# A change to a kernel

A Trainium2 kernel in raw Bass. Each change is traced through the code before it is run; then its result is given, and at the end why.

## The inputs

From the reference program:

~~~python
D_MODEL = 2048
BATCH = 1
SEQ = 256
DEPTH = 1
DEC_BATCH = 8
DEC_SEQ = 1
PAST_LEN = 2048
PAGE_SIZE = 128
POOL_WIDTH = D_MODEL // 2
POOL_WINDOWS = (2, 4, 8, 16)
N_POOL_GROUPS = len(POOL_WINDOWS)
POOL_GROUP = POOL_WIDTH // N_POOL_GROUPS
POOL_HIST = max(POOL_WINDOWS) - 1
CONV_WIDTH = D_MODEL // 2
CONV_K = 3
CONV_HIST = CONV_K - 1
D_FF = 4 * D_MODEL
IN_WIDTH = POOL_WIDTH + 3 * CONV_WIDTH + 2 * D_MODEL
N_ADA = 6
ALPHA = (2 * DEPTH) ** 0.25
BETA = (8 * DEPTH) ** -0.25
LN_EPS = 1e-5
kernel_name = "gated_pool_shortconv_deepnorm_adaln_step"
_drawn_inputs = setup_inputs
def setup_inputs(seed: int = 0) -> dict:
    key = jax.random.key(seed)
    ks = jax.random.split(key, 32)
    f32 = jnp.float32
    def nrm(k, shape, s):
        return jax.random.normal(k, shape, f32) * s
    d = {}
    d["x_prompt"] = nrm(ks[0], (BATCH, SEQ, D_MODEL), 1.0)
    d["x_sample"] = nrm(ks[1], (DEC_BATCH, DEC_SEQ, D_MODEL), 1.0)
    d["state_pool"] = nrm(ks[2], (DEPTH, DEC_BATCH, POOL_HIST, POOL_WIDTH), 1.0)
    d["state_conv"] = nrm(ks[3], (DEPTH, DEC_BATCH, CONV_HIST, CONV_WIDTH), 1.0)
    d["c_prompt"] = nrm(ks[4], (BATCH, D_MODEL), 1.0)
    d["c_sample"] = nrm(ks[5], (DEC_BATCH, D_MODEL), 1.0)
    d["w_ada"] = nrm(ks[6], (DEPTH, D_MODEL, N_ADA * D_MODEL), 0.3 * D_MODEL ** -0.5)
    d["b_ada"] = nrm(ks[7], (DEPTH, N_ADA * D_MODEL), 0.02)
    d["w_in"] = nrm(ks[8], (DEPTH, D_MODEL, IN_WIDTH), D_MODEL ** -0.5)
    d["pool_grp_w"] = nrm(ks[9], (DEPTH, N_POOL_GROUPS, POOL_GROUP, POOL_GROUP), POOL_GROUP ** -0.5)
    d["pool_scale"] = 1.0 + nrm(ks[10], (DEPTH, POOL_WIDTH), 0.1)
    d["conv_w"] = nrm(ks[11], (DEPTH, CONV_K, CONV_WIDTH), CONV_K ** -0.5)
    d["w_pool_up"] = nrm(ks[12], (DEPTH, POOL_WIDTH, D_MODEL), POOL_WIDTH ** -0.5)
    d["w_conv_up"] = nrm(ks[13], (DEPTH, CONV_WIDTH, D_MODEL), CONV_WIDTH ** -0.5)
    d["w_o"] = nrm(ks[14], (DEPTH, D_MODEL, D_MODEL), BETA * D_MODEL ** -0.5)
    d["ln1_g"] = 1.0 + nrm(ks[15], (DEPTH, D_MODEL), 0.05)
    d["ln1_b"] = nrm(ks[16], (DEPTH, D_MODEL), 0.02)
    d["w_ff1"] = nrm(ks[17], (DEPTH, D_MODEL, D_FF), D_MODEL ** -0.5)
    d["b_ff1"] = nrm(ks[18], (DEPTH, D_FF), 0.02)
    d["w_ff2"] = nrm(ks[19], (DEPTH, D_FF, D_MODEL), BETA * D_FF ** -0.5)
    d["b_ff2"] = nrm(ks[20], (DEPTH, D_MODEL), 0.02)
    d["ln2_g"] = 1.0 + nrm(ks[21], (DEPTH, D_MODEL), 0.05)
    d["ln2_b"] = nrm(ks[22], (DEPTH, D_MODEL), 0.02)
    return d
def setup_inputs(seed=0):
    import zlib
    import numpy as np
    out = dict(_drawn_inputs(seed))
    spreads = {}
    factors = {'pool_scale': 7.652, 'ln1_b': 2.88, 'b_ff1': 8.0, 'b_ff2': 8.0, 'ln2_b': 2.831}
    for name, (base, spread) in spreads.items():
        noise = np.random.default_rng([zlib.crc32(name.encode()), seed]).standard_normal(out[name].shape)
        drawn = base * np.exp(spread * noise) if base else spread * noise
        out[name] = __import__('jax').numpy.asarray(drawn.astype(out[name].dtype))
    for name, factor in factors.items():
        out[name] = (out[name] * factor).astype(out[name].dtype)
    return out
~~~

## The kernel

This version passes the check below. Parts that the changes do not touch are left out, as marked.

~~~python
from contextlib import ExitStack
import concourse.bass as bass
from concourse import mybir
F32 = mybir.dt.float32
F32R = mybir.dt.float32r
ALU = mybir.AluOpType
ACT = mybir.ActivationFunctionType
ds = bass.ds
P = 128
D = 2048
PROMPT = 256
NS = 8
TOK = PROMPT + NS
SEQS = 1 + NS
NT = D // P
# ... lines 16 to 23 left out
KC = 4
UC = 512
MT = UC // P
# ... lines 27 to 29 left out
BANKS = 4
AR = 2
ADA_UNITS = D // P // KC
GW = 512
PAIRS = 4
HU = 7
HW = 2 * UC
# ... lines 37 to 59 left out
X_FIRST = 2
V_PS, S_PS = 192, 336
SH1, SC1, GA1, SH2, SC2, GA2 = (NT * i for i in range(6))
SECTIONS = (GA1, SH2, SC2, GA2)
BLOCK = 32
C_AT = SEQS
GAP_ADA = 12
GAP_HELD = 5
GAP_FIRST, GAP_NEXT = 2, (5, 3, 2)
U2_ALL = KC + 3
LN_D = 3 + MT
C_ID, C_SEL = 0, 128
C_FIX = C_SEL + GROUP * SEQS
C_HIST = C_FIX + 64
C_ALL = C_HIST + 4 * NS
POOL_HI, POOL_LO, WIN, CONV_HI, MIX_LO = 0, 8, 16, 16, 24
Z, XC, BC, CC = 0, 8, 16, 24
MIX_HI, H_LO = 16, 16
V_AT = 32
def build_layer(nc, a, o):
    with ExitStack() as ctx:
        def sb(name, shape, dt=F32):
            return ctx.enter_context(nc.sbuf_tensor(name, shape, dt))
# ... lines 83 to 86 left out
        def sem(name):
            return ctx.enter_context(nc.semaphore(name))
# ... lines 89 to 96 left out
        Uf = sb("Uf", [P, 2 * NT, TOK])
        U = overlay("U", [P, 2 * NT, TOK], F32R, at_u)
# ... lines 99 to 102 left out
        PB = sb("PB", [P, 2 * NT, TOK])
        H = overlay("H", [P, 2 * NT, TOK], F32R, at_p)
# ... lines 105 to 108 left out
        ada = sb("ada", [P, 6 * NT, SEQS])
        at_c = here()
        c_t = sb("c_t", [P, NT, C_AT + 32])
        at_row = here()
        ada_row = sb("ada_row", [P, UC])
        cst = sb("cst", [P, C_ALL])
# ... lines 115 to 119 left out
        ident = cst[:, C_ID:C_ID + P]
# ... lines 121 to 131 left out
        first_ada = [[eight_tiles(PB, 8 * u) for u in range(ADA_UNITS)],
# ... lines 133 to 153 left out
        banks = ctx.enter_context(nc.psum_tensor("main", [P, BANKS, 512], F32))
        bank = [banks[:, i, :] for i in range(BANKS)]
        ps_ada = ctx.enter_context(nc.psum_tensor("ps_ada", [P, 512], F32))
        ps_adat = ctx.enter_context(nc.psum_tensor("ps_adat", [P, 512], F32))
        ps_a = ctx.enter_context(nc.psum_tensor("ps_a", [P, 512], F32))
        ps_b = ctx.enter_context(nc.psum_tensor("ps_b", [P, 512], F32))
        raw_landed = [sem(f"raw_landed{i}") for i in range(RAW)]
        ada_landed = [sem(f"ada_landed{i}") for i in range(AR)]
        quad_landed = [sem(f"quad_landed{i}") for i in range(AR)]
        first_landed = [sem(f"first_landed{i}") for i in range(2 * ADA_UNITS)]
        gap_landed = [sem(f"gap_landed{i}") for i in range(GAP_ADA)]
# ... lines 165 to 176 stand in the diff
        psum_free = sem("psum_free")
        ada_used = sem("ada_used")
        row_copied = sem("row_copied")
        adat_ready = sem("adat_ready")
        ada_ready = sem("ada_ready")
        section_ready = sem("section_ready")
        c_t_psum, c_t_ready = sem("c_t_psum"), sem("c_t_ready")
        vec_psum, vec_ready = sem("vec_psum"), sem("vec_ready")
        hist_psum, hist_copied, hist_ready = sem("hist_psum"), sem("hist_copied"), sem("hist_ready")
        more_vec_landed, more_x_landed = sem("more_vec_landed"), sem("more_x_landed")
        x_psum, x_ready = sem("x_psum"), sem("x_ready")
        zeroed = sem("zeroed")
        u_ready = sem("u_ready")
# ... lines 190 to 222 left out
        w_half = a["w_in"][0].rearrange("(h c p) n -> h p c n", c=2, p=P)
# ... lines 224 to 231 left out
        ps_scale = bank[2]
# ... lines 233 to 264 left out
        def _(sp):
            def load_main(s, n, src, size=US):
                sp.wait_ge(unit_split, slot_free(n))
                chunks = size // src.shape[-1]
                dst = raw[:, s, 0:size].rearrange("p (c n) -> p c n", c=chunks)
                sp.dma_start(dst, src).then_inc(raw_landed[s], 16)
            def load_ada(b, u, col):
                s = u % AR
                sp.wait_ge(ada_used, slot_free(ADA_UNITS * (b - 2) + u))
                sp.dma_start(ada_u[:, s], w_ada[u][:, :, ds(col, UC)]).then_inc(ada_landed[s], 16)
# ... lines 275 to 277 left out
            def load_quad(q, i, units):
                b, n0, spare = q * 4 + i, q * 16, 40 - q * 16
                for u in units:
                    if u < AR:
                        sp.wait_ge(ada_used, slot_free(ADA_UNITS * (b - 2) + u))
                        dst, landing = ada_raw[:, u, :], ada_landed[u]
                    else:
                        sp.wait_ge(part_done, done(n0 - 1))
                        sp.wait_ge(ada_used, slot_free(ADA_UNITS * (b - 2) + u - AR))
                        dst = quad_slot(spare, u - AR)
                        landing = quad_landed[u - AR]
                    if i < 2:
                        col = ((SH1, SC1)[i] + q * 4 + 4) * P
                        sp.dma_start(by_chunk(dst), w_ada[u][:, :, col:col + UC]).then_inc(landing, 16)
                    else:
                        k = (q - 1) * 8 + (i - 2) * 4 + u
                        sp.dma_start(dst, section_rows(k, GA1)).then_inc(landing, 16)
# ... lines 295 to 297 left out
            def load_section_pair(b, j, k0, section):
                for u in range(j + 1 - AR, j + 1):
                    s = u % AR
                    sp.wait_ge(ada_used, slot_free(ADA_UNITS * (b - 2) + u))
                    sp.dma_start(ada_raw[:, s, :], section_rows(k0 + u, section)).then_inc(ada_landed[s], 16)
            def load_first(b, u):
                for h, tile in enumerate((SH1, SC1)):
                    col = (tile + 2 * b) * P
                    sp.dma_start(first_ada[b][u][:, :, h * 2 * P:(h + 1) * 2 * P],
                                 w_ada[u][:, :, col:col + 2 * P]).then_inc(first_landed[ADA_UNITS * b + u], 16)
            def load_in(n):
                if n < 2 * HU:
                    load_main(n % RAW, n, w_half[n // HU][:, :, half_cols(n)])
                else:
                    load_main(n % RAW, n, w_in[0][:, :, n * UC:(n + 1) * UC])
            sp.dma_start(raw[0:SEQS - NS, 3, :], a["c_prompt"]).then_inc(c_landed, 16)
            sp.dma_start(raw[SEQS - NS:SEQS, 3, :], a["c_sample"]).then_inc(c_landed, 16)
            xp = a["x_prompt"][0].rearrange("(t p) n -> t p n", p=P)
            first = raw[:, 0, :].rearrange("p (c n) -> p c n", c=2)
            for h, tile, landing in ((1, SC1, scale_landed), (0, SH1, first_landed)):
# ... lines 318 to 324 stand in the diff
            load_in(1)
            load_in(2)
            sp.wait_ge(c_t_psum, 1)
            for u in range(ADA_UNITS - 1):
                load_first(1, u)
                load_in(3 + u)
            load_first(1, ADA_UNITS - 1)
            load_pair(2, 1, (SH1 + 4) * P)
            load_in(6)
            load_in(7)
            for t in range(2):
                sp.dma_start(x_rows[:, t, UC:D], xp[t][:, UC:D]).then_inc(rest_landed, 16)
# ... lines 337 to 376 left out
            def load_gap(k):
                if k in gap_after:
                    sp.wait_ge(ada_used, gap_used(gap_after[k]))
                elif k < 2:
                    sp.wait_ge(ada_used, gap_used(-1))
                elif k < GAP_HELD:
                    sp.wait_ge(part_done, done(U_WO - 1))
                else:
                    sp.wait_ge(part_done, done(U_FF - 1))
                sp.dma_start(gap_slot[k], section_rows(ADA_UNITS + k, GA2)).then_inc(gap_landed[k], 16)
# ... lines 387 to 424 left out
            for k, (t, c) in enumerate(y_part):
                cols = slice(c * UC, (c + 1) * UC)
# ... lines 427 to 432 left out
        def _(pool):
# ... lines 434 to 463 left out
            for g, s in enumerate(sums):
                two = slice(2 * g, 2 * g + 2)
# ... lines 466 to 469 left out
            for g, s in enumerate(sums):
                two = slice(2 * g, 2 * g + 2)
# ... lines 472 to 516 left out
            pool.wait_ge(ada_used, section_used(3))
# ... lines 518 to 524 left out
            pool.wait_ge(part_done, done(U_FF + 3 * 32 + 15))
# ... lines 526 to 528 left out
            for c in range(4):
                cols = slice(c * UC, (c + 1) * UC)
# ... lines 531 to 550 left out
        def _(act):
            def hi_part(s, nth, n, size=US):
                act.wait_ge(raw_landed[s], landed(nth))
                act.wait_ge(part_done, split_slot_free(n))
                nc.scalar.activation(w_hi[:, s % HL, 0:size], raw[:, s, 0:size], ACT.Copy).then_inc(hi_ready, 1)
            act.dma_start(cst[:, :], a["cst"]).then_inc(c_landed, 16)
            act.dma_start(x_sample, a["x_sample"][:, 0, :]).then_inc(x_landed, 16)
            xp = a["x_prompt"][0].rearrange("(t p) n -> t p n", p=P)
            for t in range(2):
                act.dma_start(x_rows[:, t, 0:X_FIRST * P], xp[t][:, 0:X_FIRST * P]).then_inc(x_landed, 16)
# ... lines 561 to 580 stand in the diff
                    r = nc.scalar.copy(X[:, t, 0:PROMPT], src)
                    if t == 0:
                        r = copy_samples(slice(0, X_FIRST), bank[0][:, PROMPT:PROMPT + X_FIRST * NS])
                    if t == X_FIRST:
                        r = copy_samples(slice(X_FIRST, NT), ps_b[:, S_PS:S_PS + (NT - X_FIRST) * NS])
                    r.then_inc(x_ready, 1)
            def second_u():
                act.wait_ge(ada_ready, 2)
                for t in (2, 3):
                    nc.scalar.activation(Uf[:, KC + t, 0:PROMPT], X[:, t, 0:PROMPT], ACT.Identity,
                                         bias=ada[:, SH1 + t, 0:1], scale=ada[:, SC1 + t, 0:1])
# ... lines 592 to 628 stand in the diff
                hi_part((n + 1) % RAW, (n + 1) // RAW, n + 1)
                if n == 1:
                    copy_x(range(X_FIRST, KC))
                if n == 3:
                    act.wait_ge(hist_psum, 1)
                    nc.scalar.copy(vec[:, 0:P], ps_b[:, V_PS:V_PS + P])
                    nc.scalar.copy(vec[:, V_B2:V_ALL], ps_b[:, V_PS + P:V_PS + P + NT])
                    for g, w in enumerate(POOL_W):
                        nc.scalar.mul(hist_sum[:, 2 * g:2 * g + 2, :],
                                      ps_b[:, 2 * g * NS:2 * (g + 1) * NS].rearrange("p (t s) -> p t s", t=2), 1.0 / w)
# ... lines 639 to 646 stand in the diff
                    copy_x((2 * n - 12, 2 * n - 11))
                if n == 12:
                    copy_row(2, 3)
            with act.Fori(1, 3) as q:
                for i in range(4):
                    b = act.snap(q * 4 + i)
                    n0 = act.snap(q * 16 + i * 4)
                    for j in range(4):
                        if j == 3 and i == 1:
                            copy_row(q + 2, b)
                        hi_part((j + 1) % RAW, b + (j + 1) // 4, n0 + (j + 1))
            act.wait_ge(u_ready, 5)
# ... lines 659 to 681 left out
            def pooled_hi(h):
                act.wait_ge(yp_out, h + 1)
                t = 4 * h
                nc.scalar.copy(U[:, POOL_HI + t:POOL_HI + t + 4, :],
                               Uf[:, POOL_LO + t:POOL_LO + t + 4, :]).then_inc(yp_hi, 1)
# ... lines 687 to 689 left out
            def stage_state():
                act.wait_ge(state_psum, 1)
                nc.scalar.copy(zs[0:ALL_ROWS, 0:512], ps_a[0:ALL_ROWS, :]).then_inc(state_staged, 1)
                nc.scalar.copy(zs[0:ALL_ROWS, 512:1024], ps_b[0:ALL_ROWS, :]).then_inc(state_staged, 1)
# ... lines 694 to 721 left out
            def scale_y(t):
                nc.scalar.activation(X[:, t, 0:PROMPT], G[:, t, 0:PROMPT], ACT.Identity,
                                     scale=vec[:, V_G2 + t:V_G2 + t + 1]).then_inc(y_tiles, 1)
# ... lines 725 to 730 left out
            def std(l):
                if l:
# ... lines 733 to 735 left out
                    nc.scalar.activation(stat_t[g_part], off[g_part, 0:PROMPT], ACT.Identity,
                                         scale=stat_l[g_part]).then_inc(off_parts, 1)
# ... lines 738 to 746 left out
            def scale_u2(t):
                nc.scalar.activation(Uf[:, t + t // 4 * 4 + 4, 0:PROMPT], G[:, t, 0:PROMPT], ACT.Identity,
                                     bias=ada[:, SH2 + t, 0:1], scale=ada[:, SC2 + t, 0:1])
# ... lines 750 to 763 left out
            for c in range(2, 4):
# ... lines 765 to 769 left out
                nc.scalar.copy(U[:, 8 * c:8 * c + 4, :], Uf[:, 8 * c + 4:8 * c + 8, :]).then_inc(u2_hi_ready, 1)
            def square(b, i):
# ... lines 772 to 775 left out
                nc.scalar.copy(H[:, 4 * i:4 * i + 4, :], r).then_inc(h_hi_ready, 1)
# ... lines 777 to 801 left out
            nc.scalar.activation(stat_t[b_part], rstd[b_part, 0:PROMPT], ACT.Identity,
                                 scale=stat_l[b_part]).then_inc(std_part, 1)
            act.wait_ge(col_ready, 1)
            for k in by_act:
                t, c = y_part[k]
                act.wait_ge(y_psum, k + 1)
                nc.scalar.activation(raw[:, t, c * UC:(c + 1) * UC], y_bank[k], ACT.Identity,
                                     scale=rcol[:, t:t + 1]).then_inc(y_by_act, 1)
                if k == 4:
                    act.wait_ge(ys_psum, 1)
                    nc.scalar.copy(raw[:, 2, 0:P], bank[0][:, 0:P]).then_inc(ys_copied, 1)
            t, c = y_part[by_act[-1]]
            act.wait_ge(y_by_act, len(by_act))
            act.dma_start(o["y_prompt"][0].rearrange("(t p) n -> t p n", p=P)[t][:, c * UC:(c + 1) * UC],
                          raw[:, t, c * UC:(c + 1) * UC]).then_inc(y_out, 16)
# ... lines 817 to 819 left out
        def _(dve):
            tt, ts, stt, cp = (nc.vector.tensor_tensor, nc.vector.tensor_scalar,
                               nc.vector.scalar_tensor_tensor, nc.vector.tensor_copy)
            def lo_part(s, n, size=US):
                dve.wait_ge(hi_ready, n + 1)
# ... lines 825 to 831 stand in the diff
                if len(tiles) == 2:
                    for k, tile in enumerate(tiles):
                        at = w - SEQS * (k + 1)
                        nc.vector.tensor_reduce(ada[:, ds(tile, MT), :], four[:, :, at:at + SEQS, :],
                                                mybir.AxisListType.X, ALU.add)
                    dve.drain()
                for k, tile in enumerate(tiles):
                    at = w - SEQS * (k + 1)
                    bias = vec[:, ds(tile + V_BADA, MT)].unsqueeze(2).to_broadcast([P, MT, SEQS])
                    part = ada[:, ds(tile, MT), :] if len(tiles) == 2 else src[:, :, at:at + SEQS]
                    r = tt(ada[:, ds(tile, MT), :], part, bias, ALU.add)
                r.then_inc(ada_ready, 1)
            def take_section(i):
                dve.wait_ge(ada_used, section_used(i))
# ... lines 846 to 848 left out
                bias = vec[:, tile + V_BADA:tile + V_BADA + NT].unsqueeze(2).to_broadcast([P, NT, SEQS])
                turned = ada_row[:, :].rearrange("p (t s) -> p t s", s=BLOCK)[:, :, 0:SEQS]
                tt(ada[:, tile:tile + NT, :], turned, bias, ALU.add).then_inc(section_ready, 1)
# ... lines 852 to 869 left out
            def split_u(q):
                hi4, lo4 = ds(q * 8, KC), ds(q * 8 + KC, KC)
                split(U[:, hi4, :], U[:, lo4, :], Uf[:, lo4, :]).then_inc(u_ready, 1)
# ... lines 873 to 876 left out
            cp(c_t[:, :, C_AT:C_AT + SEQS], ps_adat[:, 0:NT * SEQS].rearrange("p (t s) -> p t s", t=NT)).then_inc(c_t_ready, 1)
# ... lines 878 to 892 left out
            dve.wait_ge(vec_psum, 1)
            cp(vec[:, P:2 * P], ps_a[:, 0:P]).then_inc(vec_ready, 1)
# ... lines 895 to 899 left out
            def lo_piece(n, p):
                if n == 0 and p < 2:
                    dve.wait_ge(half_hi, p + 1)
                else:
                    dve.wait_ge(hi_ready, n + 1)
                if n < 2 * HU:
                    cols = slice(p * 2 * P, (p + 1) * 2 * P)
                    lo, r, hi = (w.rearrange("p (c n) -> p c n", c=2)[:, :, cols]
                                 for w in (w_lo[:, n % HL, :], raw[:, n % RAW, :], w_hi[:, n % HL, :]))
                else:
                    cols = slice(p * P, (p + 1) * P)
                    lo, r, hi = (w.rearrange("p (c n) -> p c n", c=KC)[:, :, cols]
                                 for w in (w_lo[:, n % HL, :], raw[:, n % RAW, :], w_hi[:, n % HL, :]))
# ... lines 913 to 922 stand in the diff
            def shift_samples(t):
# ... lines 924 to 954 stand in the diff
                   ALU.subtract).then_inc(u_ready, 1)
            dve.wait_ge(x_ready, X_FIRST)
            take_first_scale()
            take_first_shift()
            lo_piece(0, 0)
            lo_first_u(0).then_inc(u_tile, 1)
            lo_first_u(1).then_inc(u_ready, 1)
# ... lines 962 to 969 stand in the diff
                    src = banks[:, p % 2 * 2:p % 2 * 2 + 2, 0:TOK]
                    dve.wait_ge(part_done, done(n, p))
                    if n < HU:
                        cp(dst, src).then_inc(psum_free, 1)
                    else:
                        tt(dst, src, dst, ALU.add).then_inc(psum_free, 1)
                    if p == 0:
# ... lines 977 to 982 stand in the diff
                v, y = PB[:, CC:CC + PT, :], PB[:, XC:XC + PT, :]
                if at == 3:
                    dve.wait_ge(hist_ready, 1)
                    dve.drain().then_inc(z_ready, 1)
                if at == 8:
# ... lines 988 to 990 left out
                if at == 9:
# ... lines 992 to 1011 left out
                if at == 14:
                    dve.drain()
                    tt(H[:, XC:XC + PT, :], y, U[:, CONV_HI:CONV_HI + PT, :].bitcast(F32),
                       ALU.subtract).then_inc(yc_ready, 1)
            def in_block(q, i, steady=True):
                for j in range(4):
                    last = not steady and i == 3 and j == 3
                    lo_part((j + 1) % RAW, q * 16 + 4 * i + j + 1, GW if last else US)
                    for m in range(MT):
                        t = 16 * i + 4 * j + m
                        dst = PB[:, t, :] if t < 32 else G[:, t - 32, :]
                        dve.wait_ge(part_done, done(q * 16 + 4 * i + j, m))
                        tt(dst, bank[m][:, 0:TOK], dst, ALU.add).then_inc(psum_free, 1)
# ... lines 1025 to 1037 left out
            def first_tiles(n, tiles):
                for m in tiles:
                    dve.wait_ge(part_done, done(n, m))
                    cp(G[:, 4 * n + m - 32, :], bank[m][:, 0:TOK]).then_inc(psum_free, 1)
# ... lines 1042 to 1073 left out
            def up_piece(p):
                dve.wait_ge(hi_ready, U_UP + 1)
                lo, r, hi = (w.rearrange("p (c n) -> p c n", c=KC)[:, :, p * P:(p + 1) * P]
# ... lines 1077 to 1093 left out
            def up_block(n, first=False):
# ... lines 1095 to 1107 left out
                lo = Mf[:, ds(n * 4, MT), :]
# ... lines 1109 to 1225 left out
            def lo_u2(c, t, n):
                dve.wait_ge(u2_hi_ready, c)
                hi = t + t // KC * KC
# ... lines 1229 to 1264 left out
            def ff_quarter(q, first=False, last=False):
                for i in range(4):
                    for j in range(4):
                        if j == 2:
                            for m in range(MT):
                                t = 4 * i + m
                                dve.wait_ge(part_done, done(q * 32 + U_FF + 4 * i + 3, m))
                                bias = vec[:, ds(q * 16 + V_BFF1 + t, 1)]
# ... lines 1273 to 1317 left out
            nc.vector.reciprocal(rcol[:, :], ps_ada[:, 0:2]).then_inc(col_ready, 1)
            dve.drain()
            for k in by_dve:
                t, c = y_part[k]
                dve.wait_ge(y_psum, k + 1)
                ts(raw[:, t, c * UC:(c + 1) * UC], y_bank[k], rcol[:, t:t + 1], None, ALU.mult).then_inc(y_by_dve, 1)
        @block.tensor
        def _(pe):
            mm = nc.tensor.matmul
            def three(out, w, x_hi, x_lo, start, stop):
                wh, wl = w
                mm(out, wh, x_hi, start=start, stop=False)
                mm(out, wh, x_lo, start=False, stop=False)
                return mm(out, wl, x_hi, start=False, stop=stop)
            def w_of(s, c, m, width=UC):
                cols = slice(c * width + m * P, c * width + (m + 1) * P)
                return w_hi[:, s, cols], w_lo[:, s, cols]
            def tile_of(tensor, t):
                return tensor[:, ds(t, 1), :].rearrange("p a n -> p (a n)")
            def unit(j, n, t0, hi, lo, first=True, last=True, early=None, pieces=None):
                if not pieces:
                    pe.wait_ge(unit_split, split_done(n))
                for m in range(MT):
# ... lines 1341 to 1349 left out
                    r.then_inc(part_done, 1)
            def four_chunks(u, w, at=C_AT, first=True, last=True):
                for j in range(KC):
                    r = mm(ps_ada[32 * j:32 * j + 32, :], c_t[:, KC * u + j, ds(at, 32)], w[:, j, :],
                           start=first and u == 0, stop=last and u == ADA_UNITS - 1)
                return r
            def hist_sums(tiles):
                for t in tiles:
                    g = C_HIST + NS * (t // 2)
                    mm(ps_b[:, NS * t:NS * (t + 1)], hist[0:NS * HIST, t * P:(t + 1) * P],
                       cst[0:NS * HIST, g:g + NS], start=True, stop=True)
            def hist_turn(tiles):
                for t in tiles:
                    c0 = PT * NS + NS * CH * t
                    r = nc.tensor.transpose(ps_b[:, c0:c0 + NS * CH], hist[0:NS * CH, (PT + t) * P:(PT + t + 1) * P],
                                            ident[0:NS * CH, 0:NS * CH])
                r.then_inc(hist_psum, 1)
            def first_half_unit(u, h):
                if h:
# ... lines 1369 to 1415 stand in the diff
                    if n == 2:
                        hist_sums((2 * p, 2 * p + 1))
            def section_unit(i, k, w):
                blocks = w.rearrange("p (t j s) -> p j t s", j=KC, s=BLOCK)
                for j in range(KC):
                    r = mm(section_bank[i][BLOCK * j:BLOCK * j + BLOCK, :], c_t[:, k, C_AT:C_AT + BLOCK], blocks[:, j],
                           start=k == 0, stop=k == NT - 1)
                r.then_inc(ada_used, 1)
            def landed_pairs(b):
                early = isinstance(b, int) and b < A_QUAD
                return (b - 2) * 2 - (0 if early else A_LAST - A_QUAD)
            def ada_quad(q, i, units):
                b = q * 4 + i
                for u in units:
# ... lines 1430 to 1432 left out
                    else:
                        pe.wait_ge(quad_landed[u - AR], (b - A_QUAD + 1) * 16)
                        w = quad_slot(40 - q * 16, u - AR)
                    if i < 2:
                        if u == 0 and i == 0:
                            pe.wait_ge(row_copied, q + 2)
                        four_chunks(u, by_chunk(w), SEQS * i, i == 0, i == 1).then_inc(ada_used, 1)
# ... lines 1440 to 1444 left out
            def section_pair(b, j, i, k0):
                if j % AR == 0:
                    for u in range(j, j + AR):
                        pe.wait_ge(ada_landed[u % AR], (landed_pairs(b) + u // AR + 1) * 16)
                        section_unit(i, k0 + u, ada_raw[:, u % AR, :])
            def ada_unit(b, u, g, at, first, last):
                pe.wait_ge(ada_landed[u % AR], (landed_pairs(b) + u // AR + 1) * 16)
                if u == 0 and first:
                    pe.wait_ge(row_copied, g)
                four_chunks(u, ada_u[:, u % AR], at, first, last).then_inc(ada_used, 1)
            def ada_pair(b, j, g, at, first, last):
# ... lines 1456 to 1472 stand in the diff
            for t in range(NT):
                r = nc.tensor.transpose(ps_adat[:, SEQS * t:SEQS * (t + 1)], raw[0:SEQS, 3, t * P:(t + 1) * P],
                                        ident[0:SEQS, 0:SEQS])
            r.then_inc(c_t_psum, 1)
            pe.wait_ge(c_t_ready, 1)
            def turn_x(tiles):
                for t in tiles:
                    if t >= KC + 2:
                        pe.wait_ge(x_ready, t - 1)
                    b = bank[t] if t < X_FIRST else x_bank[t % 2]
                    if t in (X_FIRST, X_FIRST + 1):
                        b = ps_a[:, (t - X_FIRST) * PROMPT:(t - X_FIRST + 1) * PROMPT]
                    for k in range(2):
                        r = nc.tensor.transpose(b[:, k * P:(k + 1) * P], x_rows[:, k, t * P:(t + 1) * P], ident)
                    r.then_inc(x_psum, 1)
            def warm(count):
                for k in range(count):
                    nc.tensor.transpose(bank[3][:, 0:P], ident, ident)
            def turn_samples(tiles, dst):
                for t in tiles:
                    c0 = NS * (t - tiles[0])
                    nc.tensor.transpose(dst[:, c0:c0 + NS], x_sample[:, t * P:(t + 1) * P], ident[0:NS, 0:NS])
            first_half_unit(0, 1)
            first_half_unit(1, 1)
            pe.wait_ge(x_landed, 3 * 16)
            turn_samples(range(X_FIRST), bank[0][:, PROMPT:TOK + NS])
            turn_x(range(X_FIRST))
            pe.wait_ge(vec_landed, len(VECTORS) * 16)
            nc.tensor.transpose(ps_a[:, 0:P], ada_row[:, 0:P], ident).then_inc(vec_psum, 1)
# ... lines 1502 to 1521 stand in the diff
                if n == 3:
                    pe.wait_ge(more_vec_landed, len(MORE_VECTORS) * 16)
                    nc.tensor.transpose(ps_b[:, V_PS:V_PS + P], more_vec[:, 0, 0:P], ident)
                    nc.tensor.transpose(ps_b[:, V_PS + P:V_PS + P + NT], more_vec[0:NT, 1, 0:P], ident[0:NT, 0:NT])
                    hist_turn(range(PT))
                    second_unit(0)
                    second_unit(1)
# ... lines 1529 to 1541 stand in the diff
                    pe.wait_ge(x_ready, KC)
                    pe.wait_ge(hist_copied, 1)
                if HU <= n < HU + 6:
                    turn_x((2 * n - 10, 2 * n - 9))
            n = 2 * HU
            for m in range(MT):
                pe.wait_ge(lo_pieces, PAIRS * n + m + 1)
                if m % 2 == 0:
                    pe.wait_ge(psum_free, pair_free(PAIRS * n + m // 2))
                for c in range(KC):
                    r = three(bank[m][:, 0:TOK], w_of(n % HL, c, m), U[:, c, :], U[:, KC + c, :], c == 0, c == KC - 1)
                r.then_inc(part_done, 1)
            unit(n + 1, n + 1, 4 * (n + 1), (U, 0), (U, KC))
            def in_unit(q, i, j):
                unit(j, q * 16 + i * 4 + j, q * 64 + i * 16 + 4 * j, (U, q * 8), (U, q * 8 + KC))
            def quads(q, i, j):
                units = range(ADA_UNITS) if j == 3 else ()
                if q == 1 and i == 0:
                    units = {0: range(AR), 3: range(AR, ADA_UNITS)}.get(j, ())
                ada_quad(q, i, units)
            for q in (1, 2):
                for i in range(4):
                    for j in range(4):
                        quads(q, i, j)
# ... lines 1566 to 1572 stand in the diff
                for j in range(4):
                    section_pair(i + A_LAST, j, 1, i * 4)
                    in_unit(3, i, j)
            pe.wait_ge(pooled_ready, 1)
            for g in range(4):
                pe.wait_ge(unit_split, split_done(U_GRP + g))
                for m in range(2):
# ... lines 1580 to 1585 left out
                    r.then_inc(part_done, MT // 2)
            pe.wait_ge(cols_gathered, 1)
            pe.wait_ge(section_ready, 1)
            for t in range(PT):
                b, cols = (ps_a, ps_b)[t // 4], slice(t % 4 * P, t % 4 * P + P)
                r = nc.tensor.transpose(b[0:ALL_ROWS, cols], last_cols[:, t, :], ident)
            r.then_inc(state_psum, 1)
            def up_block(n, with_ada=True):
                for j in range(4):
# ... lines 1595 to 1597 left out
                    hi, lo = (((U, POOL_HI + k), (U, POOL_LO + k)), ((U, CONV_HI + k), (H, XC + k)))[j // 2]
# ... lines 1599 to 1604 left out
            pe.wait_ge(ada_ready, 5)
# ... lines 1606 to 1608 left out
            def pe_early_mean(l):
                pe.wait_ge(ln_in, 2 * l + 1)
                mm(ps_a[:, 0:TOK], ones, early_sum, start=True, stop=True).then_inc(ln_mean, 1)
# ... lines 1612 to 1650 left out
            at = gap_ada(0, GAP_FIRST)
# ... lines 1652 to 1674 left out
            at = gap_ada(at, GAP_NEXT[0])
# ... lines 1676 to 1757 left out
~~~

## The check

Each version is built for the chip and then run in the instruction-level simulator with its race detector on. The run must end, and the outputs must be finite and agree with the reference within bounds. A version can fail by a data race, a semaphore race, a deadlock, NaN or inf, wrong values, a read of memory that it has not written, or a refusal by the build. The simulator fills memory that was never written with NaN and refuses most reads of bytes that still belong to an earlier tile. The race detector takes semaphore waits and drains, with what follows from them, as order. Queue order serves between TensorE's matmuls and transposes, except in the row-tile case below; on another engine it does not order a compute instruction's write after an earlier compute instruction's read, whatever the distance. It also counts as data races, when nothing orders them, two engines on one PSUM bank and 32-partition quadrant, reads included; two matmuls from different row tiles of one tiling mode into one bank and quadrant; and two Pool instructions in which different Q7 cores both read or both write the same 16 partitions, the cores being counted from each operand's start partition. A wait on an engine's compute instruction covers its earlier compute instructions. Most reads of SBUF or PSUM bytes last written under another tensor's name are refused, padding included.

## Change 1, to the kernel above

~~~diff
--- before.py
+++ after.py
@@ -165,12 +165,11 @@
         c_landed, x_landed, rest_landed, vec_landed, hist_landed = (
             sem("c_landed"), sem("x_landed"), sem("rest_landed"), sem("vec_landed"), sem("hist_landed"))
         hi_ready = sem("hi_ready")
-        half_landed, half_hi, lo_pieces = sem("half_landed"), sem("half_hi"), sem("lo_pieces")
+        half_landed = [sem(f"half_landed{p}") for p in range(2)]
+        half_hi, lo_pieces = sem("half_hi"), sem("lo_pieces")
         u_samples, u_hi_ready = sem("u_samples"), sem("u_hi_ready")
         scale_landed = [sem(f"scale_landed{i}") for i in range(ADA_UNITS)]
-        scale_rows, scale_copied, scale_turned = sem("scale_rows"), sem("scale_copied"), sem("scale_turned")
-        scale_ready, u_scaled, u_shifted, u_tile = (
-            sem("scale_ready"), sem("u_scaled"), sem("u_shifted"), sem("u_tile"))
+        scale_rows, scale_ready, u_tile = sem("scale_rows"), sem("scale_ready"), sem("u_tile")
         unit_split = sem("unit_split")
         first_rows = sem("first_rows")
         part_done = sem("part_done")
@@ -318,7 +317,9 @@
                 for u in range(ADA_UNITS):
                     sp.dma_start(first_ada[0][u][:, :, h * 2 * P:(h + 1) * 2 * P],
                                  w_ada[u][:, :, tile * P:(tile + 2) * P]).then_inc(landing[u], 16)
-            sp.dma_start(first[:, :, 0:UC], w_half[0][:, :, 0:UC]).then_inc(half_landed, 16)
+            for p in range(2):
+                cols = slice(p * 2 * P, (p + 1) * 2 * P)
+                sp.dma_start(first[:, :, cols], w_half[0][:, :, cols]).then_inc(half_landed[p], 16)
             for t in range(2):
                 sp.dma_start(x_rows[:, t, X_FIRST * P:UC], xp[t][:, X_FIRST * P:UC]).then_inc(more_x_landed, 16)
             sp.dma_start(first[:, :, UC:HW], w_half[0][:, :, UC:HW]).then_inc(raw_landed[0], 16)
@@ -561,20 +562,17 @@
             for at, n, name in VECTORS:
                 act.dma_start(ada_row[at % P:at % P + n, 0:P], vector_rows(name)).then_inc(vec_landed, 16)
             def copy_row(g, b):
-                if isinstance(b, int) and b < 2:
-                    act.wait_ge(first_rows, b + 1)
+                act.wait_ge(ada_used, (b - 1) * ADA_UNITS + AR)
+                if isinstance(g, int):
+                    act.wait_ge(ada_ready, g)
                 else:
-                    act.wait_ge(ada_used, (b - 1) * ADA_UNITS + AR)
-                if isinstance(b, int) and b == 0:
-                    act.wait_ge(vec_psum, 1)
-                else:
-                    act.wait_ge(adat_ready, g)
+                    act.wait_ge(adat_ready, g - 2)
                 nc.scalar.copy(ada_row[:, :], ps_ada[:, :]).then_inc(row_copied, 1)
             def copy_samples(tiles, src):
                 return nc.scalar.copy(X[:, tiles, PROMPT:TOK], src.rearrange("p (t s) -> p t s", s=NS))
             def copy_x(tiles):
                 for t in tiles:
-                    act.wait_ge(x_psum, t + 1)
+                    act.wait_ge(x_psum, max(t + 1, KC) if t >= X_FIRST else t + 1)
                     src = bank[t][:, 0:PROMPT] if t < X_FIRST else x_bank[t % 2][:, 0:PROMPT]
                     if t in (X_FIRST, X_FIRST + 1):
                         src = ps_a[:, (t - X_FIRST) * PROMPT:(t - X_FIRST + 1) * PROMPT]
@@ -592,37 +590,30 @@
                 act.drain()
                 act.wait_ge(u_samples, 2)
                 nc.scalar.copy(U[:, 2:4, :], Uf[:, KC + 2:KC + 4, :]).then_inc(u_hi_ready, 1)
-            def copy_scale_row():
-                act.wait_ge(scale_rows, 1)
-                act.wait_ge(vec_psum, 1)
-                nc.scalar.copy(ada_row[:, 2 * P:UC], ps_scale[:, 2 * P:UC]).then_inc(scale_copied, 1)
             def scale_first_u():
                 act.wait_ge(scale_ready, 1)
                 for t in range(2):
                     nc.scalar.activation(Uf[:, KC + t, 0:PROMPT], X[:, t, 0:PROMPT], ACT.Identity,
-                                         scale=ada[:, SC1 + t, 0:1]).then_inc(u_scaled, 1)
-            def copy_shift_row():
-                act.wait_ge(first_rows, 1)
-                nc.scalar.copy(ada_row[:, 0:2 * P], ps_ada[:, 0:2 * P]).then_inc(row_copied, 1)
+                                         scale=ada[:, SC1 + t, 0:1])
+                act.drain()
             def first_hi(p):
+                act.wait_ge(half_landed[p], 16)
                 hi, r = (w[:, 0, :].rearrange("p (c n) -> p c n", c=2)[:, :, p * 2 * P:(p + 1) * 2 * P]
                          for w in (w_hi, raw))
                 nc.scalar.activation(hi, r, ACT.Copy).then_inc(half_hi, 1)
             def first_u(t):
-                act.wait_ge(u_shifted, t + 1)
-                nc.scalar.copy(U[:, t, :], Uf[:, KC + t, :]).then_inc(u_hi_ready, 1)
+                act.wait_ge(ada_ready, 1)
+                nc.scalar.activation(U[:, t, 0:PROMPT], Uf[:, KC + t, 0:PROMPT], ACT.Identity,
+                                     bias=ada[:, SH1 + t, 0:1]).then_inc(u_hi_ready, 1)
             def half_of(w, h):
                 return w[:, 0, :].rearrange("p (c n) -> p c n", c=2)[:, :, h * UC:(h + 1) * UC]
             copy_x(range(X_FIRST))
-            copy_scale_row()
             scale_first_u()
-            copy_shift_row()
-            act.wait_ge(half_landed, 16)
             act.wait_ge(part_done, split_slot_free(0))
             first_hi(0)
             first_u(0)
+            first_u(1)
             first_hi(1)
-            first_u(1)
             act.wait_ge(raw_landed[0], landed(0))
             nc.scalar.activation(half_of(w_hi, 1), half_of(raw, 1), ACT.Copy).then_inc(hi_ready, 1)
             for n in range(N_IN):
@@ -639,8 +630,6 @@
                     nc.scalar.copy(hist_conv[:, :, :].rearrange("p t (k s) -> p t k s", k=CH),
                                    ps_b[:, PT * NS:PT * NS * 3].rearrange("p (t s k) -> p t k s", t=PT, k=CH)
                                    ).then_inc(hist_copied, 1)
-                if n == 5:
-                    copy_row(1, 1)
                 if n == 6:
                     second_u()
                 if 8 <= n < 14:
@@ -825,7 +814,7 @@
                 tt(w_lo[:, s % HL, 0:size], raw[:, s, 0:size], w_hi[:, s % HL, 0:size].bitcast(F32),
                    ALU.subtract).then_inc(unit_split, 1)
             def take_ada(g, *tiles):
-                dve.wait_ge(adat_ready, g + 1)
+                dve.wait_ge(adat_ready, g - 1)
                 w = len(tiles) * SEQS
                 src = ps_adat[:, 0:MT * w].rearrange("p (t s) -> p t s", t=MT)
                 four = ps_adat[:, :].rearrange("p (t g s) -> p t s g", t=MT, g=KC)
@@ -913,10 +902,13 @@
                 tt(lo, r, hi.bitcast(F32), ALU.subtract).then_inc(lo_pieces, 1)
                 if p == PAIRS - 1:
                     dve.drain().then_inc(unit_split, 1)
-            two = ps_adat[:, 0:MT * SEQS].rearrange("p (t s) -> p t s", t=MT)
-            def take_two(tile, k):
+            def turn_first(bank, at, blocks):
+                cols = slice(at * BLOCK, (at + blocks) * BLOCK)
+                return nc.vector.transpose(ada_row[:, cols], bank[:, 0:blocks * BLOCK])
+            def take_two(tile, at):
                 bias = vec[:, V_BADA + tile:V_BADA + tile + 2].unsqueeze(2).to_broadcast([P, 2, SEQS])
-                return tt(ada[:, tile:tile + 2, :], two[:, 2 * k:2 * k + 2, :], bias, ALU.add)
+                turned = ada_row[:, at * BLOCK:(at + 2) * BLOCK].rearrange("p (t s) -> p t s", s=BLOCK)
+                return tt(ada[:, tile:tile + 2, :], turned[:, :, 0:SEQS], bias, ALU.add)
             def scale_samples(t):
                 return tt(Uf[:, KC + t:KC + t + 2, PROMPT:TOK], X[:, t:t + 2, PROMPT:TOK],
                           ada[:, SC1 + t:SC1 + t + 2, 1:SEQS], ALU.mult)
@@ -924,31 +916,39 @@
                 s2 = Uf[:, KC + t:KC + t + 2, PROMPT:TOK]
                 return tt(s2, s2, ada[:, SH1 + t:SH1 + t + 2, 1:SEQS], ALU.add)
             def take_second():
-                dve.wait_ge(adat_ready, 2)
-                take_two(SH1 + 2, 0)
-                take_two(SC1 + 2, 1).then_inc(ada_ready, 1)
+                dve.wait_ge(first_rows, 2)
+                turn_first(ps_ada, 8, 4).then_inc(row_copied, 1)
+                dve.drain()
+                take_two(SH1 + 2, 8)
+                take_two(SC1 + 2, 10).then_inc(ada_ready, 1)
                 dve.drain()
                 dve.wait_ge(x_ready, 2 * X_FIRST)
                 scale_samples(2)
                 dve.drain()
                 shift_samples(2).then_inc(u_samples, 1)
             def take_first_scale():
-                dve.wait_ge(scale_turned, 1)
-                take_two(SC1, 1).then_inc(scale_ready, 1)
+                dve.wait_ge(scale_rows, 1)
+                turn_first(ps_scale, 4, 2)
+                dve.drain()
+                take_two(SC1, 4).then_inc(scale_ready, 1)
                 dve.drain()
                 scale_samples(0)
             def take_first_shift():
-                dve.wait_ge(adat_ready, 1)
-                take_two(SH1, 0).then_inc(ada_ready, 1)
-                dve.drain()
-                shift_samples(0).then_inc(u_samples, 1)
-                for t in range(2):
-                    dve.wait_ge(u_scaled, t + 1)
-                    u = Uf[:, KC + t, 0:PROMPT]
-                    ts(u, u, ada[:, SH1 + t, 0:1], None, ALU.add).then_inc(u_shifted, 1)
+                dve.wait_ge(first_rows, 1)
+                turn_first(ps_ada, 6, 2).then_inc(row_copied, 1)
+                dve.drain()
+                take_two(SH1, 6).then_inc(ada_ready, 1)
+                dve.drain()
+                shift_samples(0)
+                dve.drain()
+                hi, lo = U[:, 0:2, PROMPT:TOK], slice(KC, KC + 2)
+                cp(hi, Uf[:, lo, PROMPT:TOK]).then_inc(u_samples, 1)
+                dve.drain()
+                tt(U[:, lo, PROMPT:TOK], Uf[:, lo, PROMPT:TOK], hi.bitcast(F32), ALU.subtract)
             def lo_first_u(t):
                 dve.wait_ge(u_hi_ready, t + 1)
-                return tt(U[:, KC + t, :], Uf[:, KC + t, :], U[:, t, :].bitcast(F32), ALU.subtract)
+                return stt(U[:, KC + t, 0:PROMPT], Uf[:, KC + t, 0:PROMPT], ada[:, SH1 + t, 0:1],
+                           U[:, t, 0:PROMPT].bitcast(F32), ALU.add, ALU.subtract)
             def lo_second_u():
                 dve.wait_ge(u_hi_ready, 3)
                 tt(U[:, KC + 2:KC + 4, :], Uf[:, KC + 2:KC + 4, :], U[:, 2:4, :].bitcast(F32),
@@ -962,8 +962,6 @@
             lo_piece(0, 1)
             lo_piece(0, 2)
             def half_block(n):
-                if n == HU - 1:
-                    take_second()
                 for p in range(PAIRS):
                     t = n % HU * 8 + 2 * p
                     dst = PB[:, t:t + 2, :] if t < 32 else G[:, t - 32:t - 30, :]
@@ -977,6 +975,8 @@
                         lo_piece(n, PAIRS - 1)
                     else:
                         lo_piece(n + 1, p - 1)
+                    if n == HU - 2 and p == 1:
+                        take_second()
                     if n == HU - 1 and p == 1:
                         lo_second_u()
             def conv_step(at):
@@ -1369,47 +1369,57 @@
                     pe.wait_ge(scale_landed[u], 16)
                 else:
                     pe.wait_ge(first_landed[u], 16)
-                cols = slice(h * 2 * P, (h + 1) * 2 * P)
+                out = ps_scale if h else ps_ada
                 for j in range(KC):
-                    out = ps_scale if h else ps_ada
-                    r = mm(out[32 * j:32 * j + 32, cols], c_t[:, KC * u + j, C_AT:C_AT + 32],
-                           first_ada[0][u][:, j, cols], start=u == 0, stop=u == ADA_UNITS - 1)
+                    blocks = first_ada[0][u][:, j, h * 2 * P:(h + 1) * 2 * P].rearrange("p (t q s) -> p q t s",
+                                                                                       q=KC, s=BLOCK)
+                    for q in range(KC):
+                        r = mm(out[BLOCK * q:BLOCK * q + BLOCK, 0:2 * BLOCK], c_t[:, KC * u + j, C_AT:C_AT + BLOCK],
+                               blocks[:, q], start=u == 0 and j == 0, stop=u == ADA_UNITS - 1 and j == KC - 1)
                 if u == ADA_UNITS - 1:
                     r.then_inc(scale_rows if h else first_rows, 1)
-            def first_turn(h):
-                if h:
-                    pe.wait_ge(scale_copied, 1)
-                else:
-                    pe.wait_ge(row_copied, 1)
-                for m in (2 * h, 2 * h + 1):
-                    r = mm(ps_adat[:, SEQS * m:SEQS * (m + 1)], ada_row[:, m * P:(m + 1) * P],
-                           cst[:, C_SEL:C_SEL + SEQS], start=True, stop=True)
-                r.then_inc(scale_turned if h else adat_ready, 1)
             def second_unit(u):
                 if u == 0:
                     pe.wait_ge(row_copied, 1)
                 pe.wait_ge(first_landed[ADA_UNITS + u], 2 * 16)
-                r = four_chunks(u, first_ada[1][u])
+                for j in range(KC):
+                    blocks = first_ada[1][u][:, j].rearrange("p (t q s) -> p q t s", q=KC, s=BLOCK)
+                    for q in range(KC):
+                        r = mm(ps_ada[BLOCK * q:BLOCK * q + BLOCK, 0:4 * BLOCK], c_t[:, KC * u + j, C_AT:C_AT + BLOCK],
+                               blocks[:, q], start=u == 0 and j == 0, stop=u == ADA_UNITS - 1 and j == KC - 1)
                 if u == ADA_UNITS - 1:
                     r.then_inc(first_rows, 1)
                 elif u < AR:
                     r.then_inc(ada_used, 1)
+            def first_pair():
+                w = [w_of(0, c, e, HW) for e in range(2) for c in range(2)]
+                acc = [bank[e][:, 0:TOK] for e in range(2)]
+                pe.wait_ge(u_samples, 1)
+                pe.wait_ge(u_hi_ready, 1)
+                pe.wait_ge(half_hi, 1)
+                for e in range(2):
+                    mm(acc[e], w[2 * e][0], U[:, 0, :], start=True, stop=False)
+                pe.wait_ge(lo_pieces, 1)
+                for e in range(2):
+                    mm(acc[e], w[2 * e][1], U[:, 0, :], start=False, stop=False)
+                pe.wait_ge(u_tile, 1)
+                for e in range(2):
+                    mm(acc[e], w[2 * e][0], U[:, KC, :], start=False, stop=False)
+                pe.wait_ge(u_ready, 1)
+                for e in range(2):
+                    r = three(acc[e], w[2 * e + 1], U[:, 1, :], U[:, KC + 1, :], False, True)
+                r.then_inc(part_done, 1)
             def half_unit(n):
                 h = n // HU
                 if n == 0:
-                    pe.wait_ge(u_tile, 1)
+                    first_pair()
                 else:
                     pe.wait_ge(u_ready, h + 1)
-                for p in range(PAIRS):
+                for p in range(1 if n == 0 else 0, PAIRS):
                     pe.wait_ge(lo_pieces, PAIRS * n + p + 1)
                     if PAIRS * n + p >= 2:
                         pe.wait_ge(psum_free, pair_free(PAIRS * n + p))
-                    order = [(e, c) for e in range(2) for c in range(2)]
-                    if n == 0 and p == 0:
-                        order = [(e, c) for c in range(2) for e in range(2)]
-                    for k, (e, c) in enumerate(order):
-                        if n == 0 and p == 0 and k == 2:
-                            pe.wait_ge(u_ready, 1)
+                    for e, c in ((e, c) for e in range(2) for c in range(2)):
                         r = three(bank[p % 2 * 2 + e][:, 0:TOK], w_of(n % HL, c, 2 * p + e, HW), U[:, 2 * h + c, :],
                                   U[:, KC + 2 * h + c, :], c == 0, c == 1)
                     r.then_inc(part_done, 1)
@@ -1456,17 +1466,12 @@
                 if j % AR == 0:
                     for u in range(j, j + AR):
                         ada_unit(b, u, g, at, first, last)
-            def ada_turn(g, blocks=1):
+            def ada_turn(g):
                 pe.wait_ge(row_copied, g + 1)
-                if not (isinstance(g, int) and g == 0):
-                    pe.wait_ge(ada_ready, g)
-                w = blocks * SEQS
+                pe.wait_ge(ada_ready, g)
                 for m in range(MT):
                     row = ada_row[:, m * P:(m + 1) * P]
-                    if blocks == 2:
-                        r = nc.tensor.transpose(ps_adat[:, m * P:(m + 1) * P], row, ident)
-                    else:
-                        r = mm(ps_adat[:, w * m:w * (m + 1)], row, cst[:, C_SEL:C_SEL + w], start=True, stop=True)
+                    r = nc.tensor.transpose(ps_adat[:, m * P:(m + 1) * P], row, ident)
                 r.then_inc(adat_ready, 1)
             pe.sem_inc(part_done, HL * MT)
             pe.wait_ge(c_landed, 3 * 16)
@@ -1502,20 +1507,18 @@
             first_half_unit(2, 1)
             first_half_unit(3, 1)
             first_half_unit(0, 0)
-            first_turn(1)
+            turn_samples(range(X_FIRST, NT), ps_b[:, S_PS:512])
             first_half_unit(1, 0)
             warm(6)
             first_half_unit(2, 0)
             warm(6)
             first_half_unit(3, 0)
-            warm(5)
-            first_turn(0)
-            pe.wait_ge(more_x_landed, 2 * 16)
-            pe.wait_ge(vec_ready, 1)
-            turn_samples(range(X_FIRST, NT), ps_b[:, S_PS:512])
-            turn_x(range(X_FIRST, KC))
-            warm(2)
+            warm(8)
             for n in range(2 * HU):
+                if n == 1:
+                    pe.wait_ge(more_x_landed, 2 * 16)
+                    pe.wait_ge(vec_ready, 1)
+                    turn_x(range(X_FIRST, KC))
                 if n == 2:
                     pe.wait_ge(x_ready, KC)
                     pe.wait_ge(hist_landed, 2 * 16)
@@ -1529,13 +1532,11 @@
                 if n == 5:
                     second_unit(2)
                     second_unit(3)
-                if n == HU - 1:
-                    ada_turn(1)
                 if n >= HU - 1 and n % 2 == 0:
                     b, j = divmod(n - HU + 1, 4)
                     ada_pair(b + 2, j, 2, SEQS * b, b == 0, b == 1)
                 if n == 2 * HU - 1:
-                    ada_turn(2, 2)
+                    ada_turn(2)
                 half_unit(n)
                 if n == HU:
                     pe.wait_ge(rest_landed, 2 * 16)
@@ -1566,7 +1567,7 @@
                         pe.wait_ge(u_ready, q + 2)
                         in_unit(q, i, j)
                     if i == 1:
-                        ada_turn(q + 2, 2)
+                        ada_turn(q + 2)
             pe.wait_ge(u_ready, 5)
             pe.wait_ge(row_copied, 5)
             for i in range(4):
~~~

### Trace

**Step 1. Hunks in order.**
- Semaphores: `half_landed` becomes a list of two; `scale_copied`, `scale_turned`, `u_scaled` and `u_shifted` go.
- SP: the first half of `w_half[0]` is loaded as two 256-column pieces into `raw[:, 0]`.
- ACT `copy_row`: waits `ada_ready >= g` for an int `g`, else `adat_ready >= g - 2`. `copy_x` waits for `x_psum` 4 for tiles 2 and 3.
- ACT start: row copies go; `first_u` writes `U[:, t, 0:PROMPT]` with a bias; `first_hi` waits per piece; `copy_row(1, 1)` goes.
- DVE: `take_ada` waits `g - 1`; `turn_first` transposes PSUM blocks into `ada_row`; samples are split on DVE; `lo_first_u` becomes `stt`; `take_second` moves to n = 5, p = 1.
- PE: first and second ada units are laid out by column quadrant; `first_turn` goes; `first_pair` is new; `turn_samples`/`turn_x` move; `ada_turn(1)` goes; `ada_turn` always transposes.

**Step 2. Split load.** `first_hi(p)` waits `half_landed[p]` to 16, and each semaphore has one DMA. Piece p covers columns 256p to 256p+255 of both chunks, exactly what `first_hi(p)` reads. The other half waits on `raw_landed[0]`. No increment is shared, so it holds.

**Step 3. Layout of the new ada matmuls.** For `first_half_unit`, `"p (t q s) -> p q t s"` on 256 columns gives t=2, q=4, s=32. Output row 32q+seq, column 32t+s holds the product for weight column 128t+32q+s. A 32×32 block transpose puts that at partition 32q+s, column 32t+seq, which is what `turned[:, :, 0:SEQS]` reads as tile t. Contraction pairs `c_t[:, KC * u + j]` with chunk j. For the second set t=4 in 128 columns: tiles SH1+2, SH1+3, SC1+2, SC1+3; `take_two(SH1 + 2, 8)` and `take_two(SC1 + 2, 10)` match blocks 8–9 and 10–11.

Can a start flag clear a live sum? `start=u == 0 and j == 0` occurs once per q, and q is a separate 32-partition quadrant. The Trainium skill's PSUM page says the clear covers the bank on written quadrants only, so quadrant q's later j accumulate. All matmuls span 128 rows, so no two row tiles meet. All four quadrants are written before the transposes read.

**Step 4. PSUM banks.** `ps_scale` is bank 2. `take_first_scale` reads it after `scale_rows` 1. PE next writes bank 2 at unit 0, p=1, without `psum_free`, but after `lo_pieces` 2. `lo_piece(0, 1)` follows that transpose on DVE, so the wait covers the read. `warm` writes bank 3 only.

`ps_ada`: DVE reads after `first_rows` 1 and raises `row_copied`; `second_unit(0)` waits `row_copied` 1. The second read, after `first_rows` 2, raises it to 2; `ada_unit` with u=0 and g=2 waits for 2. Closed.

Banks 0 and 1: ACT's `copy_x` and `copy_samples` read them; `first_pair` waits `half_hi` 1, a later ACT instruction. Closed.

`ps_a`: the vector transpose is read by DVE, and `turn_x` at n=1 waits `vec_ready`. Tiles 2 and 3 share `ps_a`; ACT now waits for both through `max(t + 1, KC)`, so tile 3's PE write cannot collide with tile 2's read. `ps_b`: samples take columns 336 to 447, read after `x_psum` 4; PE's history matmuls at n=2 wait `x_ready` 4.

**Step 5. `ada_row`.** Vectors occupy columns 0–127. `turn_first` writes 128–191, 192–255 and 256–383, never those columns, so dropping ACT's `vec_psum` wait costs nothing. Each transpose is followed by `dve.drain()` before `take_two`. ACT's full overwrite in `copy_row(2, 3)` waits `ada_used` 10, after PE's vector read, and `ada_ready` 2, which follows all DVE reads of the row. Hidden overlays at `at_row` cannot be seen.

**Step 6. Counts.** `row_copied`: DVE 1 and 2, `copy_row(2, 3)` 3, the loop 4 and 5. `ada_turn(g)` waits 3, 4, 5. ACT's increment 3 follows `ada_ready` 2, which follows DVE's increment 2, so two engines incrementing are ordered. `adat_ready`: `ada_turn(2)` gives 1, then 2, 3. The loop's `copy_row(q + 2, b)` waits q: 1 and 2, each the previous turn's end. `take_ada(g)` waits g−1: 1, 2, 3. `ada_ready` still reaches 2 before `take_ada`, then 5. Any further `adat_ready` user on left-out lines is unseen.

**Step 7. U and Uf share an overlay, it seems.** `U = overlay("U", ..., at_u)` beside `Uf` suggests that they are the same bytes; are names and orders right? ACT writes `Uf[:, 4+t, 0:256]`, drains, reads it in `first_u`, and writes `U[:, t, 0:256]`. DVE `lo_first_u` waits `u_hi_ready` t+1, then reads Uf 0:256 and writes `U[:, 4+t, 0:256]` in place. Samples: DVE scales, shifts, copies to U, subtracts in place, with drains between. Uf's sample bytes are not read again after being renamed, because `lo_first_u` stops at `PROMPT`.

The value is (scaled + shift) − hi, where hi is rounded scaled + shift; the unshifted Uf is not needed elsewhere in the printed lines. `stt` has two SBUF inputs starting at partition 0 and an fp32 pointer scalar, so it is legal.

Does ACT's scale read X safely after its own copies? `scale_ready` comes from DVE after `x_ready` 2, so the order is carried round.

**Step 8. `first_pair`.** `w[2 * e + c]` is chunk c of tile e. The terms are hi·hi, lo·hi, hi·lo for chunk 0, then `three` for chunk 1: six products per bank, first with start, last with stop. `U[:, 0]` needs `u_hi_ready` 1 and `u_samples` 1; the copy covers both tiles' samples. `U[:, 4]` needs `u_tile` 1, whose instruction follows the sample subtraction. `U[:, 1]` and `U[:, 5]` need `u_ready` 1, which follows `u_hi_ready` 2 through DVE. One `part_done` is raised for the pair, as for other pairs; the loop continues from p=1.

**Step 9. Progress.** ACT: `copy_x`, scale, `first_hi(0)`, `first_u(0)` (waits `ada_ready` 1), `first_u(1)`, `first_hi(1)`. DVE: scale, shift, `lo_piece(0, 0)`, `lo_first_u(0)`, `lo_first_u(1)`, `lo_piece(0, 1)`. No cycle: the shift needs only `first_rows` from PE, issued before unit 0.

At n=1 ACT's `hi_part(2)` needs unit 0 finished, then `x_psum` 4, which PE raises before unit 1; PE waits for `x_ready` 4 only at n=2. At n=5 PE issues `second_unit(2)`, `(3)` before the unit, so `take_second` finds `first_rows` 2. At n=6 `ada_pair` needs `row_copied` 2, already due from n=5, and `lo_second_u` needs `u_hi_ready` 3 from ACT's `second_u`, behind `hi_part(7)`, which needs unit 5 only. Unit 0's later pieces and middle units keep their waits.

**Step 10. Weighing.** No printed line shows a fault. The riskiest new access is PE's unguarded-looking write to bank 2 after DVE's transposed read of `ps_scale`, closed by `pe.wait_ge(lo_pieces, PAIRS * n + p + 1)` at p=1. What remains is left-out code, chiefly overlays near `ada_row` and other users of `adat_ready`. The version is expected to pass.

Verdict before the run: it passes the check (chance of passing: 84 in 100).

### Result

The version passed the check. It also gave the right result on a Trainium2 chip.

## Why change 1 passed

A near version failed with a semaphore race:

~~~text
SemaphoreRace: Activation (I-924) waits for semaphore $134 half_landed >= 16, which can be met by SP (I-71) (incremented it to 16) and also by SP (I-72) (incremented it to 32): on hardware the wait may pass after either.
~~~

From that version to this one:

~~~diff
--- before.py
+++ after.py
@@ -166,5 +166,6 @@
             sem("c_landed"), sem("x_landed"), sem("rest_landed"), sem("vec_landed"), sem("hist_landed"))
         hi_ready = sem("hi_ready")
-        half_landed, half_hi, lo_pieces = sem("half_landed"), sem("half_hi"), sem("lo_pieces")
+        half_landed = [sem(f"half_landed{p}") for p in range(2)]
+        half_hi, lo_pieces = sem("half_hi"), sem("lo_pieces")
         u_samples, u_hi_ready = sem("u_samples"), sem("u_hi_ready")
         scale_landed = [sem(f"scale_landed{i}") for i in range(ADA_UNITS)]
@@ -319,5 +320,5 @@
             for p in range(2):
                 cols = slice(p * 2 * P, (p + 1) * 2 * P)
-                sp.dma_start(first[:, :, cols], w_half[0][:, :, cols]).then_inc(half_landed, 16)
+                sp.dma_start(first[:, :, cols], w_half[0][:, :, cols]).then_inc(half_landed[p], 16)
             for t in range(2):
                 sp.dma_start(x_rows[:, t, X_FIRST * P:UC], xp[t][:, X_FIRST * P:UC]).then_inc(more_x_landed, 16)
@@ -572,5 +573,5 @@
             def copy_x(tiles):
                 for t in tiles:
-                    act.wait_ge(x_psum, t + 1)
+                    act.wait_ge(x_psum, max(t + 1, KC) if t >= X_FIRST else t + 1)
                     src = bank[t][:, 0:PROMPT] if t < X_FIRST else x_bank[t % 2][:, 0:PROMPT]
                     if t in (X_FIRST, X_FIRST + 1):
@@ -597,5 +598,5 @@
                 act.drain()
             def first_hi(p):
-                act.wait_ge(half_landed, 16 * (p + 1))
+                act.wait_ge(half_landed[p], 16)
                 hi, r = (w[:, 0, :].rearrange("p (c n) -> p c n", c=2)[:, :, p * 2 * P:(p + 1) * 2 * P]
                          for w in (w_hi, raw))
~~~

The riskiest place is the split of the first `w_half[0]` load. Two SP DMAs now fill columns 0–255 and 256–511 of each chunk, and ACT's `first_hi(0)` should start when the first piece is in.

The passing version gives each piece its own semaphore. `half_landed = [sem(f"half_landed{p}") for p in range(2)]` makes them, `.then_inc(half_landed[p], 16)` raises them and `act.wait_ge(half_landed[p], 16)` waits on them. Only piece p's DMA can bring that count to 16.

The near version raised one `half_landed` from both DMAs and waited `16 * (p + 1)`. Its message names ACT I-924 waiting for `half_landed >= 16`, which SP I-71 (to 16) or SP I-72 (to 32) can meet. I-924 is likely the wait in `first_hi(0)`, and the two SP instructions likely the two pieces. The diff's other change, the `max(t + 1, KC)` wait in `copy_x`, concerns the `ps_a` bank that tiles 2 and 3 share (step 4); the message does not report on it.

The message applies the deciding rule: an increment that a wait did not count must not be able to meet it, unless that increment is ordered after the wait or after the increments that the wait counted. The Trainium skill's DMA page supplies the physical reason. A DMA counts its up to 16 engines one by one, and completion is not FIFO per issuing engine. Early completions of the second piece could fill the count to 16 before the first has fully landed, and `first_hi(0)` would then read stale weights. That effect was not run for this kernel on a chip.

The trace in hindsight. Step 2 decided it: one DMA per semaphore, and `first_hi(p)` reads exactly piece p. The near version's message confirms that this was the live risk, although the trace's last step ranked the bank 2 write above it.

A false step. Step 9: "PE waits for `x_ready` 4 only at n=2". `pe.wait_ge(x_ready, KC)` stands again under `if n == HU:`, that is n = 7. The conclusion stands, since neither wait precedes n = 2.

Step 7's shared overlay rests on the left-out `at_u`, and step 9's "needs unit 0 finished" on the left-out `split_slot_free`. The pass settles the doubts about overlays at `at_row` and unseen `adat_ready` users for the simulator's check; the separate chip run gave the right result.

To carry over. When one DMA is split into pieces that a consumer takes one at a time, check that each piece in flight raises its own semaphore, so that no wait on a partial total can be met by another piece's increments.
